# A change to a kernel

A Trainium2 kernel in Tile for eight cores. Each change is traced through the code before it is run; then its result is given, and at the end why.

## The reference

~~~python
import math
import jax, jax.numpy as jnp
from jax import lax
import numpy as np
D_MODEL = 1024
BATCH = 1
SEQ = 512
DEPTH = 1
DEC_BATCH = 1
DEC_SEQ = 1024
PAST_LEN = 128
MIX_WIDTH = D_MODEL
HEAD_DIM = 64
N_HEADS = 8
N_KV = 2
GROUP = N_HEADS // N_KV
ATTN_WIDTH = N_HEADS * HEAD_DIM
CONV_CH = MIX_WIDTH - ATTN_WIDTH
CONV_K = 31
WINDOW = 128
BLOCK = 128
N_BUCKETS = 32
MAX_DISTANCE = 128
D_FF = 2816
FFN_CONV_K = 3
PROJ_WIDTH = ATTN_WIDTH + 2 * N_KV * HEAD_DIM + 2 * CONV_CH
EPS = 1e-6
NEG = -1e30
kernel_name = "hybrid_bidir_window_gqa_conformer_convffn"
def _rmsnorm(x, g):
    x32 = x.astype(jnp.float32)
    y = x32 * lax.rsqrt(jnp.mean(x32 * x32, axis=-1, keepdims=True) + EPS)
    return (y * g.astype(jnp.float32)).astype(x.dtype)
def _layernorm(x, g, b):
    x32 = x.astype(jnp.float32)
    mu = jnp.mean(x32, axis=-1, keepdims=True)
    xc = x32 - mu
    y = xc * lax.rsqrt(jnp.mean(xc * xc, axis=-1, keepdims=True) + EPS)
    return (y * g.astype(jnp.float32) + b.astype(jnp.float32)).astype(x.dtype)
def _dwconv(x, w, b):
    k = w.shape[0]
    pad = (k - 1) // 2
    y = lax.conv_general_dilated(
        x, w[:, None, :].astype(x.dtype), window_strides=(1,), padding=[(pad, pad)],
        dimension_numbers=("NWC", "WIO", "NWC"), feature_group_count=x.shape[-1])
    return y + b.astype(x.dtype)
def _t5_buckets(rel):
    nb = N_BUCKETS // 2
    ret = (rel > 0).astype(jnp.int32) * nb
    n = jnp.abs(rel)
    max_exact = nb // 2
    nf = jnp.maximum(n, 1).astype(jnp.float32)
    large = max_exact + (jnp.log(nf / max_exact) / math.log(MAX_DISTANCE / max_exact)
                         * (nb - max_exact)).astype(jnp.int32)
    large = jnp.minimum(large, nb - 1)
    return ret + jnp.where(n < max_exact, n, large)
def _band_bias(rel_bias):
    qi = jnp.arange(BLOCK, dtype=jnp.int32)[:, None]
    kj = jnp.arange(3 * BLOCK, dtype=jnp.int32)[None, :] - BLOCK
    rel = kj - qi
    vals = rel_bias.astype(jnp.float32)[_t5_buckets(rel)]
    vals = jnp.transpose(vals, (2, 0, 1)).reshape(N_KV, GROUP, BLOCK, 3 * BLOCK)
    band = jnp.abs(rel) <= WINDOW
    return vals, band
def _band_blocks(t, nb):
    b = t.shape[0]
    tp = jnp.pad(t, ((0, 0), (BLOCK, BLOCK), (0, 0), (0, 0))).reshape(b, nb + 2, BLOCK, N_KV, HEAD_DIM)
    return jnp.concatenate([tp[:, :-2], tp[:, 1:-1], tp[:, 2:]], axis=2)
def _window_attn(q, k, v, bias, band, sink):
    b, s, _ = q.shape
    nb = s // BLOCK
    qb = q.reshape(b, nb, BLOCK, N_KV, GROUP, HEAD_DIM)
    kb = _band_blocks(k.reshape(b, s, N_KV, HEAD_DIM), nb)
    vb = _band_blocks(v.reshape(b, s, N_KV, HEAD_DIM), nb)
    kpos = jnp.arange(nb)[:, None] * BLOCK + jnp.arange(3 * BLOCK)[None, :] - BLOCK
    kvalid = (kpos >= 0) & (kpos < s)
    mask = band[None] & kvalid[:, None, :]
    sc = jnp.einsum("bnqhgd,bnkhd->bnhgqk", qb, kb,
                    preferred_element_type=jnp.float32) * (HEAD_DIM ** -0.5)
    sc = sc + bias[None, None]
    sc = jnp.where(mask[None, :, None, None], sc, NEG)
    sk = sink.astype(jnp.float32).reshape(N_KV, GROUP, 1, 1)
    m = jnp.maximum(jnp.max(sc, axis=-1, keepdims=True), sk)
    p = jnp.exp(sc - m)
    denom = jnp.sum(p, axis=-1, keepdims=True) + jnp.exp(sk - m)
    p = (p / denom).astype(v.dtype)
    o = jnp.einsum("bnhgqk,bnkhd->bnqhgd", p, vb)
    return o.reshape(b, s, ATTN_WIDTH)
def _trunk(x, bias, band, norm_attn_g, w_in, attn_sink, conv_dw_w, conv_dw_b, conv_ln_g,
           conv_ln_b, w_out, norm_ffn_g, w_up, ffn_dw_w, ffn_dw_b, w_down, norm_final_g):
    kv_w = N_KV * HEAD_DIM
    for l in range(DEPTH):
        h = _rmsnorm(x, norm_attn_g[l])
        z = h @ w_in[l]
        q = z[..., :ATTN_WIDTH]
        k = z[..., ATTN_WIDTH:ATTN_WIDTH + kv_w]
        v = z[..., ATTN_WIDTH + kv_w:ATTN_WIDTH + 2 * kv_w]
        c0 = ATTN_WIDTH + 2 * kv_w
        ca = z[..., c0:c0 + CONV_CH]
        cb = z[..., c0 + CONV_CH:]
        a_out = _window_attn(q, k, v, bias, band, attn_sink[l])
        c = ca * jax.nn.sigmoid(cb)
        c = _dwconv(c, conv_dw_w[l], conv_dw_b[l])
        c = jax.nn.silu(_layernorm(c, conv_ln_g[l], conv_ln_b[l]))
        x = x + jnp.concatenate([a_out, c], axis=-1) @ w_out[l]
        h = _rmsnorm(x, norm_ffn_g[l])
        u = _dwconv(h @ w_up[l], ffn_dw_w[l], ffn_dw_b[l])
        x = x + (jax.nn.silu(u[..., :D_FF]) * u[..., D_FF:]) @ w_down[l]
    return _rmsnorm(x, norm_final_g)
def setup_float32(seed: int = 0) -> dict:
    key = jax.random.key(0)
    ks = jax.random.split(key, 20)
    f32 = jnp.float32
    nrm = lambda k, shape, scale: jax.random.normal(k, shape, f32) * scale
    return {
        "x_prompt": nrm(ks[0], (BATCH, SEQ, D_MODEL), 1.0),
        "x_sample": nrm(ks[1], (DEC_BATCH, DEC_SEQ, D_MODEL), 1.0),
        "rel_bias": nrm(ks[2], (N_BUCKETS, N_HEADS), 0.5),
        "norm_attn_g": 1.0 + nrm(ks[3], (DEPTH, D_MODEL), 0.02),
        "w_in": nrm(ks[4], (DEPTH, D_MODEL, PROJ_WIDTH), D_MODEL ** -0.5),
        "attn_sink": nrm(ks[5], (DEPTH, N_HEADS), 0.5),
        "conv_dw_w": nrm(ks[6], (DEPTH, CONV_K, CONV_CH), CONV_K ** -0.5),
        "conv_dw_b": nrm(ks[7], (DEPTH, CONV_CH), 0.02),
        "conv_ln_g": 1.0 + nrm(ks[8], (DEPTH, CONV_CH), 0.02),
        "conv_ln_b": nrm(ks[9], (DEPTH, CONV_CH), 0.02),
        "w_out": nrm(ks[10], (DEPTH, MIX_WIDTH, D_MODEL), MIX_WIDTH ** -0.5),
        "norm_ffn_g": 1.0 + nrm(ks[11], (DEPTH, D_MODEL), 0.02),
        "w_up": nrm(ks[12], (DEPTH, D_MODEL, 2 * D_FF), D_MODEL ** -0.5),
        "ffn_dw_w": nrm(ks[13], (DEPTH, FFN_CONV_K, 2 * D_FF), FFN_CONV_K ** -0.5),
        "ffn_dw_b": nrm(ks[14], (DEPTH, 2 * D_FF), 0.02),
        "w_down": nrm(ks[15], (DEPTH, D_FF, D_MODEL), D_FF ** -0.5),
        "norm_final_g": 1.0 + nrm(ks[16], (D_MODEL,), 0.02),
    }
def reference_float32(x_prompt, x_sample, rel_bias, norm_attn_g, w_in, attn_sink, conv_dw_w, conv_dw_b,
              conv_ln_g, conv_ln_b, w_out, norm_ffn_g, w_up, ffn_dw_w, ffn_dw_b, w_down,
              norm_final_g):
    bias, band = _band_bias(rel_bias)
    y_prompt = _trunk(x_prompt, bias, band, norm_attn_g, w_in, attn_sink, conv_dw_w, conv_dw_b,
                      conv_ln_g, conv_ln_b, w_out, norm_ffn_g, w_up, ffn_dw_w, ffn_dw_b, w_down,
                      norm_final_g)
    y_sample = _trunk(x_sample, bias, band, norm_attn_g, w_in, attn_sink, conv_dw_w, conv_dw_b,
                      conv_ln_g, conv_ln_b, w_out, norm_ffn_g, w_up, ffn_dw_w, ffn_dw_b, w_down,
                      norm_final_g)
    return (y_prompt, y_sample)
_drawn_inputs = setup_float32
def setup_float32(seed=0):
    import zlib
    import numpy as np
    out = dict(_drawn_inputs(seed))
    spreads = {}
    factors = {'norm_attn_g': 5.847,
     'attn_sink': 8.0,
     'conv_dw_b': 13.579,
     'conv_ln_g': 20.672,
     'conv_ln_b': 20.55,
     'norm_ffn_g': 10.892,
     'ffn_dw_b': 11.234,
     'norm_final_g': 23.557}
    for name, (base, spread) in spreads.items():
        noise = np.random.default_rng([zlib.crc32(name.encode()), seed]).standard_normal(out[name].shape)
        drawn = base * np.exp(spread * noise) if base else spread * noise
        out[name] = __import__('jax').numpy.asarray(drawn.astype(out[name].dtype))
    for name, factor in factors.items():
        out[name] = (out[name] * factor).astype(out[name].dtype)
    return out
def setup_inputs():
    return {k: jnp.asarray(v).astype(jnp.bfloat16) for k, v in setup_float32(0).items()}
def reference(**inputs):
    out = reference_float32(**{k: v.astype(jnp.float32) for k, v in inputs.items()})
    return jax.tree.map(lambda v: v.astype(jnp.bfloat16), out)
~~~

## The kernel

This version passes the check below.

~~~python
import math
import numpy as np
import ml_dtypes
import concourse.bass as bass
import concourse.tile as tile
from concourse import mybir
from concourse.libnrt import PhysicalAddress, logical_to_physical_core_id
from concourse.replica_groups import get_dma_mask_from_physical
F32 = mybir.dt.float32
BF = mybir.dt.bfloat16
ALU = mybir.AluOpType
ACTF = mybir.ActivationFunctionType
AX = mybir.AxisListType
ENG = mybir.EngineType
NB = ml_dtypes.bfloat16
D = 1024
NCORE = 8
OWN = 192
HALO = 129
WIN = OWN + 2 * HALO
NT = 4
TR = [128, 128, 128, WIN - 384]
NQ = OWN + 2
DFF = 2816
NF = DFF // 128
EPS = 1e-6
NEG = -1e30
SEQ_EDGES = (0, 512, 1536)
NSEG = 198
PIECES = ((0, 64), (64, 64), (128, 32), (160, 32))
def input_shard_spec():
    return {}
def _seq(tok):
    tok = np.asarray(tok)
    return (tok >= 0).astype(int) + (tok >= 512).astype(int) + (tok >= 1536).astype(int)
def _buckets(rel):
    nb = 16
    ret = (rel > 0).astype(np.int32) * nb
    n = np.abs(rel)
    me = nb // 2
    nf = np.maximum(n, 1).astype(np.float32)
    large = me + (
        np.log(nf / np.float32(me)) / np.float32(math.log(128 / me)) * np.float32(nb - me)
    ).astype(np.int32)
    large = np.minimum(large, nb - 1)
    return ret + np.where(n < me, n, large)
def _tables():
    t = {}
    ident = np.eye(128, dtype=np.float32)
    rev = ident[:, ::-1]
    m32 = (np.arange(128)[:, None] % 32 == np.arange(32)[None, :]).astype(np.float32)
    t["cst"] = np.concatenate([ident, rev, m32], 1).astype(NB)
    p = np.arange(128)
    t["pair"] = np.concatenate([p[:, None] % n == p[None, :] % n for n in (64, 32)], 1).astype(np.float32)
    rel = np.arange(512) - 255
    oh = np.zeros((33, 512), np.float32)
    oh[_buckets(rel), np.arange(512)] = 1.0
    oh[32] = np.where(np.abs(rel) <= 128, 0.0, NEG)
    t["oh"] = oh.astype(NB)
    sel = np.zeros((31, 4, 8), np.float32)
    for k in range(31):
        sel[k, k % 4, k // 4] = 0.5
    t["sel"] = sel.reshape(31, 32).astype(NB)
    am = np.zeros((NCORE, 128, 706), np.float32)
    cm = np.zeros((NCORE, 256 + NSEG), np.float32)
    for r in range(NCORE):
        a, b = OWN * r, OWN * r + 128
        p = np.arange(128)
        q1 = _seq(a - 1 + 127 - p)[:, None]
        k1 = _seq(a - 129 + np.arange(384))[None, :]
        q2 = _seq(a + 127 + 65 - p[:66])[:, None]
        k2 = _seq(a - 1 + np.arange(322))[None, :]
        am[r, :, :384] = np.where(q1 == k1, 0.0, NEG)
        am[r, :66, 384:] = np.where(q2 == k2, 0.0, NEG)
        cm[r, :160] = _seq(a - 16 + np.arange(160)) == _seq(a)
        cm[r, 160:256] = _seq(b - 15 + np.arange(96)) == _seq(b)
        for s in range(3):
            ref = _seq(a) if s < 2 else _seq(b)
            cm[r, 256 + 66 * s : 256 + 66 * s + 66] = _seq(a - 1 + 64 * s + np.arange(66)) == ref
    t["am"] = am.astype(NB)
    t["cm"] = cm.astype(NB)
    t["z"] = np.zeros((128, D), np.float32).astype(NB)
    return t
def _pieces(r):
    out = []
    w = 0
    while w < WIN:
        g = OWN * r - HALO + w
        end = min(WIN, (w // 128 + 1) * 128)
        if g < 0:
            src, row, n = 2, 0, -g
        elif g < 512:
            src, row, n = 0, g, 512 - g
        elif g < 1536:
            src, row, n = 1, g - 512, 1536 - g
        else:
            src, row, n = 2, 0, WIN
        n = min(n, end - w)
        out.append((w // 128, w % 128, n, src, row))
        w += n
    return out
def send_to_rank0(tc, cc, sem, gat, y):
    for arm in tc.SwitchCoreId([ENG.Pool], n=256):
        r = arm.logical % NCORE
        base = arm.logical - r
        phys = [logical_to_physical_core_id(base + i, arm.node_id_4) for i in range(NCORE)]
        if r:
            to = PhysicalAddress.from_phys(phys[0], node_id=arm.node_id_4)
            mask = get_dma_mask_from_physical(phys[r], phys[0])
            cc.remote_dma(gat[r], y, remote_sem=sem, pid=to.pnc, routing_id=to.rid, dma_engine_mask=mask)
        else:
            total = sum(bin(get_dma_mask_from_physical(phys[i], phys[0])).count("1") for i in range(1, NCORE))
            cc.wait_inc(sem, total, acquire=[gat[:]])
def kernel(tc, ins, outs):
    nc = tc.nc
    V, S, G, T, SY = nc.vector, nc.scalar, nc.gpsimd, nc.tensor, nc.sync
    tab = {k: nc.inline_tensor(v, name=f"tab_{k}") for k, v in _tables().items()}
    w_in, w_out, w_up, w_dn = ins["w_in"], ins["w_out"], ins["w_up"], ins["w_down"]
    with (
        tc.sbuf_pool(name="wts", bufs=1) as wp,
        tc.sbuf_pool(name="cst", bufs=1) as cp,
        tc.sbuf_pool(name="act", bufs=1) as ap_,
        tc.sbuf_pool(name="wup", bufs=5) as up_,
        tc.psum_pool(name="ps", bufs=1) as pp,
        tc.tile_pool(name="dr", bufs=1, space=bass.MemoryType.DRAM) as dp,
    ):
        def mm_tile(shape, dt=F32, name="mm"):
            return pp.tile(shape, dt, tag="mm", bufs=4, name=name)
        def s_tile(shape, name="s"):
            return pp.tile(shape, F32, tag="s", bufs=4, name=name)
        sq_done = []
        def rsqrt(dst, src, scale=1.0):
            n = src.shape[0]
            sq_done[:] = [S.activation(dst, src, ACTF.Sqrt, scale=scale, bias=epst[0:n, :])]
            V.reciprocal(dst, dst)
        gat = [nc.dram_tensor(f"gat{i}", (NCORE, 128, n * D // 128), BF) for i, (t0, n) in enumerate(PIECES)]
        xt = [ap_.tile([128, D], BF, name=f"xt{t}") for t in range(NT)]
        am = ap_.tile([128, 706], BF, name="am")
        cmk = cp.tile([128, 256 + NSEG], BF, name="cmk")
        rows1 = cp.tile([8, 128], BF, name="rows1")
        cst = cp.tile([128, 288], BF, name="cst")
        ident, rev, m32 = cst[:, 0:128], cst[:, 128:256], cst[:, 256:288]
        epst = cp.tile([128, 1], F32, name="epst")
        V.memset(epst[:], EPS)
        epst2 = cp.tile([128, 1], F32, name="epst2")
        half = cp.tile([128, 1], F32, name="half")
        V.memset(half[:], -0.5)
        rb = cp.tile([33, 8], BF, name="rb")
        V.memset(rb[:], 1.0)
        oh = cp.tile([33, 512], BF, name="oh")
        G.dma_start(out=rb[0:32, :], in_=ins["rel_bias"][:, :])
        G.dma_start(out=oh[:], in_=tab["oh"][:, :])
        srcs = [ins["x_prompt"], ins["x_sample"]]
        def load_x(e, tt):
            for arm in tc.SwitchCoreId([ENG.SP, ENG.Activation], n=256):
                for t, p0, n, src, row in _pieces(arm.logical % 8):
                    if t == tt:
                        s = tab["z"][0:n, :] if src == 2 else srcs[src][0, row : row + n, :]
                        e.dma_start(out=xt[t][p0 : p0 + n, :], in_=s)
        with tc.manual_schedule(engines={ENG.Activation}):
            S.dma_start(out=cst[:], in_=tab["cst"][:, :])
            S.dma_start(out=rows1[:], in_=ins["norm_attn_g"][0].rearrange("(m p) -> m p", p=128))
            load_x(S, 2)
            load_x(S, 3)
            S.activation(epst2[:], epst[:], ACTF.Sqrt)
        cw = cp.tile([31, 512], BF, name="cw")
        G.dma_start(out=cw[:], in_=ins["conv_dw_w"][0])
        sel = cp.tile([31, 32], BF, name="sel")
        G.dma_start(out=sel[:], in_=tab["sel"][:, :])
        snk = cp.tile([128, 8], BF, name="snk")
        G.dma_start(out=snk[:], in_=ins["attn_sink"][0:1, :].to_broadcast([128, 8]))
        rows = cp.tile([88, 3, 128], BF, name="rows")
        G.dma_start(out=rows[8:16, 0, :], in_=ins["norm_ffn_g"][0].rearrange("(m p) -> m p", p=128))
        G.dma_start(out=rows[16:20, 0, :], in_=ins["conv_dw_b"][0].rearrange("(m p) -> m p", p=128))
        G.dma_start(out=rows[20:24, 0, :], in_=ins["conv_ln_g"][0].rearrange("(m p) -> m p", p=128))
        G.dma_start(out=rows[24:28, 0, :], in_=ins["conv_ln_b"][0].rearrange("(m p) -> m p", p=128))
        G.dma_start(out=rows[0:8, 0, :], in_=ins["norm_ffn_g"][0].rearrange("(m p) -> m p", p=128))
        G.dma_start(out=rows[0:88, 1, :], in_=ins["ffn_dw_w"][0, 0:2].rearrange("k (m p) -> (k m) p", p=128))
        G.dma_start(out=rows[0:44, 2, :], in_=ins["ffn_dw_w"][0, 2].rearrange("(m p) -> m p", p=128))
        G.dma_start(out=rows[44:88, 2, :], in_=ins["ffn_dw_b"][0].rearrange("(m p) -> m p", p=128))
        wi = wp.tile([128, 8, 1792], BF, name="wi", offset=0)
        wo = wp.tile([128, 8, D], BF, name="wo", offset=28672)
        wd = wp.tile([128, NF, D], BF, name="wd", offset=0)
        wi_src = w_in[0].rearrange("(k p) n -> p k n", p=128)
        wo_src = w_out[0].rearrange("(m p) n -> p m n", p=128)
        wu = []
        wu_src = w_up[0].rearrange("(k p) (h n) -> p k h n", p=128, h=2)
        wd_src = w_dn[0].rearrange("(f p) n -> p f n", p=128)
        bm1 = ap_.tile([128, 8, 384], BF, name="bm1")
        bm2 = ap_.tile([128, 8, 322], BF, name="bm2")
        c2 = ap_.tile([128, 1028], BF, name="c2")
        V.memset(c2[:, 1024:1028], 0.0)
        X4 = ap_.tile([128, 4, 1024], BF, name="X4", tag="X4")
        def load_wi(k0, k1, c0, c1):
            SY.dma_start(out=wi[:, k0:k1, c0:c1], in_=wi_src[:, k0:k1, c0:c1])
        def load_shifts():
            for j in range(4):
                for s in range(4):
                    (SY, G)[s % 2].dma_start(out=X4[32 * s : 32 * s + 32, j, :], in_=c2[32 * j : 32 * j + 32, s : s + 1024])
        def load_rest():
            for i in range(NF // 2):
                wt = up_.tile([128, 8, 2, 256], BF, name="wu")
                for h in range(2):
                    SY.dma_start(out=wt[:, :, h, :], in_=wu_src[:, :, h, 256 * i : 256 * i + 256])
                wu.append(wt)
            for f0, f1 in ((0, 7), (7, 14), (14, 22)):
                SY.dma_start(out=wd[:, f0:f1, :], in_=wd_src[:, f0:f1, :])
            SY.dma_start(out=pairf[:], in_=tab["pair"][:, :])
            for h in range(2):
                SY.dma_start(out=gfB[64 * h : 64 * h + 64, :], in_=ins["norm_final_g"][512 * h : 512 * h + 512].unsqueeze(0).to_broadcast([64, 512]))
            for h in range(4):
                SY.dma_start(out=gfC[32 * h : 32 * h + 32, :], in_=ins["norm_final_g"][256 * h : 256 * h + 256].unsqueeze(0).to_broadcast([32, 256]))
        gfB = cp.tile([128, 512], BF, name="gfB")
        gfC = cp.tile([128, 256], BF, name="gfC")
        pairf = cp.tile([128, 256], F32, name="pairf")
        sched = tc.manual_schedule(engines={ENG.SP})
        sched.__enter__()
        load_x(SY, 1)
        load_x(SY, 0)
        load_wi(0, 4, 0, 512)
        load_wi(4, 8, 0, 512)
        onesf = cp.tile([128, 128], F32, name="onesf")
        V.memset(onesf[:], 1.0)
        o1024 = cp.tile([128, 128], BF, name="o1024")
        V.memset(o1024[:], 1.0 / 1024)
        o512 = cp.tile([128, 128], BF, name="o512")
        V.memset(o512[:], 1.0 / 512)
        wz = cp.tile([128, 512], BF, name="wz")
        V.memset(wz[:], 0.0)
        wps = s_tile([128, 512], name="wps")
        for i in range(8):
            T.matmul(wps[:], lhsT=wz[:, 0:128], rhs=wz[:], start=True, stop=True)
        g1 = cp.tile([128, 8], F32, name="g1")
        tg = mm_tile([128, 8], BF, name="tg")
        T.transpose(tg[:], rows1[:], ident[0:8, 0:8])
        V.tensor_copy(g1[:], tg[:])
        pT = mm_tile([8, 512], name="pT")
        T.matmul(pT[:], lhsT=rb[:], rhs=oh[:], start=True, stop=True)
        tb = cp.tile([8, 512], BF, name="tb")
        V.tensor_copy(tb[:], pT[:])
        tbd = dp.tile([8, 512], BF, name="tbd")
        full = tbd[:, :]
        SY.dma_start(out=tbd[:, :], in_=tb[:])
        load_wi(0, 8, 512, 768)
        load_wi(0, 8, 1280, 1536)
        SY.dma_start(out=bm1[:], in_=bass.AP(tensor=full.tensor, offset=full.offset, ap=[[1, 128], [512, 8], [1, 384]]))
        load_wi(0, 8, 768, 1024)
        for arm in tc.SwitchCoreId([ENG.SP], n=256):
            SY.dma_start(out=am[:], in_=tab["am"][arm.logical % 8])
            SY.dma_start(out=cmk[:], in_=tab["cm"][arm.logical % 8 : arm.logical % 8 + 1, :].to_broadcast([128, 256 + NSEG]))
        load_wi(0, 8, 1536, 1792)
        load_wi(0, 8, 1024, 1280)
        SY.dma_start(out=bm2[0:66], in_=bass.AP(tensor=full.tensor, offset=full.offset + 62, ap=[[1, 66], [512, 8], [1, 322]]))
        SY.dma_start(out=wo[:, 0:4, :], in_=wo_src[:, 0:4, :])
        ss = ap_.tile([128, NT], F32, name="ss")
        junk = ap_.tile([128, D], BF, name="junk")
        junk2 = ap_.tile([128, D], BF, name="junk2", tag="brev")
        V.memset(ss[:], 1.0)
        hT = ap_.tile([128, 8, WIN], BF, name="hT")
        for t in (1, 2, 0, 3):
            n = TR[t]
            if t == 1:
                V.tensor_tensor_reduce(junk2[0:n, :], xt[t][0:n, :], xt[t][0:n, :], scale=1.0, scalar=0.0, op0=ALU.mult, op1=ALU.add, accum_out=ss[0:n, t : t + 1])
            else:
                S.activation(junk[0:n, :], xt[t][0:n, :], ACTF.Square, accum_out=ss[0:n, t : t + 1])
            pt = mm_tile([128, 8, 128], BF, name="xT")
            for k in range(8):
                T.transpose(pt[:, k, 0:n], xt[t][0:n, 128 * k : 128 * k + 128], ident[0:n, 0:n])
            V.tensor_tensor(
                hT[:, :, 128 * t : 128 * t + n], pt[:, :, 0:n],
                g1[:].unsqueeze(2).to_broadcast([128, 8, n]), ALU.mult,
            )
        rs1 = ap_.tile([128, NT], F32, name="rs1")
        rsqrt(rs1[:], ss[:], 1.0 / D)
        rsB = ap_.tile([128, WIN], F32, name="rsB")
        pr = s_tile([128, WIN], name="pr")
        dg = ap_.tile([128, NT, 128], F32, name="dg")
        for t in range(NT):
            n = TR[t]
            V.tensor_scalar(dg[0:n, t, 0:n], ident[0:n, 0:n], rs1[0:n, t : t + 1], None, ALU.mult)
            T.matmul(pr[:, 128 * t : 128 * t + n], lhsT=onesf[0:n, :], rhs=dg[0:n, t, 0:n], start=True, stop=True)
        V.tensor_copy(rsB[:], pr[:])
        W4 = ap_.tile([128, 128, 32], BF, name="W4")
        wv = mm_tile([128, 128], name="wv")
        for s in range(4):
            for g in range(16):
                T.matmul(wv[32 * s : 32 * s + 32, 8 * g : 8 * g + 8], lhsT=cw[0:31, 32 * g : 32 * g + 32], rhs=sel[:, 8 * s : 8 * s + 8], start=True, stop=True)
        wvs = cp.tile([128, 128], BF, name="wvs")
        V.tensor_copy(wvs[:], wv[:])
        for i in range(4):
            G.tensor_tensor(
                W4[:, 32 * i : 32 * i + 32],
                wvs[:, 32 * i : 32 * i + 32].unsqueeze(2).to_broadcast([128, 32, 32]),
                m32.unsqueeze(1).to_broadcast([128, 32, 32]),
                ALU.mult,
            )
        qT = ap_.tile([128, 4, NQ], BF, name="qT")
        def back(t, n):
            return bass.AP(tensor=t.tensor, offset=t.offset + n - 1, ap=[list(t.ap[0]), [-1, n]])
        pqs = []
        for g in range(4):
            pq = mm_tile([128, NQ], name="pq")
            pqs.append(pq)
            for k in range(8):
                for v in range(2):
                    c = 256 * v + 64 * g
                    T.matmul(pq[64 * v : 64 * v + 64, :], lhsT=wi[:, k, c : c + 64], rhs=hT[:, k, 128 : 128 + NQ], start=k == 0, stop=k == 7)
        for g in range(4):
            pq = pqs[g]
            V.scalar_tensor_tensor(back(qT[:, g, :], NQ), pq[:], 0.125, rsB[:, 128 : 128 + NQ], ALU.mult, ALU.mult)
        kT = ap_.tile([128, WIN], BF, name="kT")
        pk = mm_tile([128, WIN], name="pk")
        for k in range(8):
            T.matmul(pk[:], lhsT=wi[:, k, 512:640], rhs=hT[:, k, :], start=k == 0, stop=k == 7)
        kT_done = V.tensor_tensor(kT[:], pk[:], rsB[:], ALU.mult)
        vs = ap_.tile([128, NT, 128], BF, name="vs")
        for t in range(NT):
            n = TR[t]
            pv = mm_tile([128, 128], name="pv")
            for k in range(8):
                T.matmul(pv[0:n, :], lhsT=hT[:, k, 128 * t : 128 * t + n], rhs=wi[:, k, 640:768], start=k == 0, stop=k == 7)
            S.activation(vs[0:n, t, :], pv[0:n, :], ACTF.Copy, scale=rs1[0:n, t : t + 1])
        vec = cp.tile([128, 28], F32, name="vec")
        fw = cp.tile([128, 2, 88], F32, name="fw")
        tv = mm_tile([128, 3, 88], BF, name="tv")
        for i, n in ((0, 28), (1, 88), (2, 88)):
            T.transpose(tv[:, i, 0:n], rows[0:n, i, :], ident[0:n, 0:n])
        V.tensor_copy(vec[:], tv[:, 0, 0:28])
        V.tensor_copy(fw[:], tv[:, 1:3, :])
        g2, cvb, lng, lnb = vec[:, 8:16], vec[:, 16:20], vec[:, 20:24], vec[:, 24:28]
        snkn = cp.tile([128, 8], F32, name="snkn")
        with tc.issue_after(kT_done.ins):
            V.tensor_scalar(snkn[:], snk[:], -1.0, None, ALU.mult)
            V.tensor_tensor(bm1[:], bm1[:], am[:, 0:384].unsqueeze(1).to_broadcast([128, 8, 384]), ALU.add)
        G.tensor_tensor(bm2[0:66], bm2[0:66], am[0:66, 384:706].unsqueeze(1).to_broadcast([66, 8, 322]), ALU.add)
        mixT = ap_.tile([128, 8, NQ], BF, name="mixT")
        nm = [ap_.tile([128, 8], F32, name=f"nm{i}") for i in range(2)]
        sm = [ap_.tile([128, 8], F32, name=f"sm{i}") for i in range(2)]
        es = [ap_.tile([128, 8], F32, name=f"es{i}") for i in range(2)]
        units = ((128, 66, 0, 384, bm1), (66, 0, 128, 322, bm2))
        Ps = {}
        def scores(u, g):
            nq, j0, k0, nk, bm = units[u]
            pss = [s_tile([128, 512]) for _ in range(2)]
            for v in range(2):
                T.matmul(pss[v][0:nq, 0:nk], lhsT=qT[64 * v : 64 * v + 64, g, j0 : j0 + nq], rhs=kT[64 * v : 64 * v + 64, k0 : k0 + nk], start=True, stop=True)
            for v in range(2):
                h = 4 * v + g
                sr = ap_.tile([128, 384], F32, name="sr", bufs=4)
                V.tensor_tensor_reduce(
                    sr[0:nq, 0:nk], pss[v][0:nq, 0:nk], bm[0:nq, h, 0:nk], scale=-1.0, scalar=snkn[0:nq, h : h + 1],
                    op0=ALU.add, op1=ALU.min, accum_out=nm[u][0:nq, h : h + 1],
                )
                P = ap_.tile([128, 384], BF, name="P", bufs=10)
                S.activation(P[0:nq, 0:nk], sr[0:nq, 0:nk], ACTF.Exp, scale=-1.0, bias=nm[u][0:nq, h : h + 1], accum_out=sm[u][0:nq, h : h + 1])
                Ps[u, h] = P
        es1_done = []
        def denominators(u):
            nq = units[u][0]
            V.tensor_tensor(es[u][0:nq, :], nm[u][0:nq, :], snkn[0:nq, :], ALU.subtract)
            es1_done[:] = [S.activation(es[u][0:nq, :], es[u][0:nq, :], ACTF.Exp)]
            V.tensor_tensor(sm[u][0:nq, :], sm[u][0:nq, :], es[u][0:nq, :], ALU.add)
            V.reciprocal(sm[u][0:nq, :], sm[u][0:nq, :])
        PTs = {}
        def transposes(u, g):
            nq, j0, k0, nk, bm = units[u]
            pt = mm_tile([128, 3, 2, 128], BF, name="ptp")
            PT = ap_.tile([128, 3, 2, 128], BF, name="PT", bufs=4)
            for v in range(2):
                for c in range(3):
                    kc = min(128, nk - 128 * c)
                    T.transpose(pt[0:kc, c, v, 0:nq], Ps[u, 4 * v + g][0:nq, 128 * c : 128 * c + kc], ident[0:nq, 0:nq])
            if g % 2 == 0:
                V.tensor_copy(PT[:, 0:2, :, 0:nq], pt[:, 0:2, :, 0:nq])
                V.tensor_copy(PT[0:kc, 2, :, 0:nq], pt[0:kc, 2, :, 0:nq])
            else:
                S.copy(PT[:, 0:2, :, 0:nq], pt[:, 0:2, :, 0:nq])
                S.copy(PT[0:kc, 2, :, 0:nq], pt[0:kc, 2, :, 0:nq])
            PTs[u, g] = PT
        def values(u):
            nq, j0, k0, nk, bm = units[u]
            po = mm_tile([128, 8, 64], name="po")
            for g in range(4):
                for v in range(2):
                    h = 4 * v + g
                    for c in range(3):
                        kc = min(128, nk - 128 * c)
                        T.matmul(po[0:nq, h, :], lhsT=PTs[u, g][0:kc, c, v, 0:nq], rhs=vs[0:kc, k0 // 128 + c, 64 * v : 64 * v + 64], start=c == 0, stop=c == 2)
            o = ap_.tile([128, 8, 64], BF, name="o", bufs=2)
            V.tensor_tensor(o[0:nq], po[0:nq], sm[u][0:nq, :].unsqueeze(2).to_broadcast([nq, 8, 64]), ALU.mult)
            pm_ = mm_tile([128, 4, 128], name="pmx")
            for m in range(4):
                T.matmul(pm_[:, m, 0:nq], lhsT=o[0:nq, 2 * m : 2 * m + 2, :].rearrange("p a d -> p (a d)"), rhs=rev[0:nq, 128 - nq : 128], start=True, stop=True)
            q0 = 0 if u == 0 else 128
            S.copy(mixT[:, 0:4, q0 : q0 + nq], pm_[:, :, 0:nq])
        C0 = 113
        def glu(ct):
            pcb = mm_tile([128, 225], name="pcb")
            for k in range(8):
                T.matmul(pcb[:], lhsT=wi[:, k, 1280 + 128 * ct : 1408 + 128 * ct], rhs=hT[:, k, C0 : C0 + 225], start=k == 0, stop=k == 7)
            pca = mm_tile([128, 225], name="pca")
            for k in range(8):
                T.matmul(pca[:], lhsT=wi[:, k, 768 + 128 * ct : 896 + 128 * ct], rhs=hT[:, k, C0 : C0 + 225], start=k == 0, stop=k == 7)
            cb = ap_.tile([128, 225], BF, name="cb", bufs=2)
            V.tensor_tensor(cb[:], pcb[:], rsB[:, C0 : C0 + 225], ALU.mult)
            S.activation(cb[:], cb[:], ACTF.Tanh, scale=0.5)
            ca = ap_.tile([128, 225], BF, name="ca", bufs=2)
            V.tensor_tensor(ca[:], pca[:], rsB[:, C0 : C0 + 225], ALU.mult)
            cg = ap_.tile([128, 225], BF, name="cg", bufs=2)
            V.scalar_tensor_tensor(cg[:], cb[:], 1.0, ca[:], ALU.add, ALU.mult)
            G.tensor_tensor(c2[:, 256 * ct : 256 * ct + 160], cg[:, 0:160], cmk[:, 0:160], ALU.mult)
            G.tensor_tensor(c2[:, 256 * ct + 160 : 256 * ct + 256], cg[:, 129:225], cmk[:, 160:256], ALU.mult)
        cT = ap_.tile([128, 4, NQ], BF, name="cT")
        def conv(ct):
            pc = mm_tile([128, NQ], name="pc")
            for lo, n, x0 in ((0, 129, 0), (129, 65, 160)):
                for i in range(8):
                    for j in range(4):
                        g = 4 * ct + j
                        T.matmul(pc[32 * j : 32 * j + 32, lo : lo + n], lhsT=W4[:, 8 * g + i, :], rhs=X4[:, j, 256 * ct + x0 + 4 * i : 256 * ct + x0 + 4 * i + n], start=i == 0, stop=i == 7)
            S.activation(cT[:, ct, :], pc[:], ACTF.Identity, bias=cvb[:, ct : ct + 1])
        glu(0)
        scores(0, 0)
        glu(1)
        scores(0, 1)
        glu(2)
        scores(0, 2)
        glu(3)
        load_shifts()
        SY.dma_start(out=wo[:, 4:8, :], in_=wo_src[:, 4:8, :])
        load_rest()
        sched.__exit__(None, None, None)
        scores(0, 3)
        denominators(0)
        for g in range(4):
            transposes(0, g)
        values(0)
        for g in range(4):
            scores(1, g)
        for ct in range(4):
            conv(ct)
        pm = s_tile([128, NQ], name="pm")
        for ct in range(4):
            T.matmul(pm[:], lhsT=o512[:], rhs=cT[:, ct, :], start=ct == 0, stop=ct == 3)
        xc = ap_.tile([128, 4, NQ], F32, name="xc", tag="brev")
        V.tensor_tensor(xc[:], cT[:], pm[:].unsqueeze(1).to_broadcast([128, 4, NQ]), ALU.subtract)
        sq = ap_.tile([128, 4, NQ], BF, name="sq")
        S.activation(sq[:], xc[:], ACTF.Square)
        pvv = s_tile([128, NQ], name="pvv")
        for ct in range(4):
            T.matmul(pvv[:], lhsT=o512[:], rhs=sq[:, ct, :], start=ct == 0, stop=ct == 3)
        denominators(1)
        with tc.issue_after(es1_done[0].ins):
            S.activation(epst2[:], epst[:], ACTF.Sqrt)
        for g in range(4):
            transposes(1, g)
        values(1)
        rl = ap_.tile([128, NQ], F32, name="rl")
        rsqrt(rl[:], pvv[:])
        with tc.issue_after(sq_done[0].ins):
            S.activation(epst2[:], epst[:], ACTF.Silu)
        for ct in range(4):
            yc = ap_.tile([128, NQ], BF, name="yc", bufs=2)
            V.tensor_tensor(yc[:], xc[:, ct, :], rl[:], ALU.mult)
            ln_done = S.activation(mixT[:, 4 + ct, :], yc[:], ACTF.Silu, scale=lng[:, ct : ct + 1], bias=lnb[:, ct : ct + 1])
        x2T = ap_.tile([128, 8, NQ], BF, name="x2T")
        q2 = ap_.tile([128, 8, NQ], BF, name="q2")
        rs2 = ap_.tile([128, NQ], F32, name="rs2")
        rsM = ap_.tile([128, 3, 66], F32, name="rsM")
        h2 = ap_.tile([128, 8, 3, 66], BF, name="h2")
        def segs(t, s0, ns):
            return bass.AP(tensor=t.tensor, offset=t.offset + 64 * s0, ap=[list(t.ap[0]), [64, ns], [1, 66]])
        halves = ((0, 130, 0, 2), (130, NQ, 2, 1))
        pyA = [s_tile([128, 2, 256], name="py") for _ in range(4)]
        pyB = [mm_tile([128, 4, 128], name="pyb") for _ in range(2)]
        pys = ([t[:, i, 0:130] for t in pyA for i in range(2)], [t[:, i, 0:64] for t in pyB for i in range(4)])
        def out_attn(c, k):
            lo, hi, s0, ns = halves[c]
            py = pys[c][k]
            first = k % (2 if c == 0 else 4) == 0
            if c == 0:
                T.matmul(py[:, 0:128], lhsT=xt[1][:, 128 * k : 128 * k + 128], rhs=ident, start=first, stop=False, skip_group_check=True)
                T.matmul(py[:, 128:130], lhsT=xt[2][0:66, 128 * k : 128 * k + 128], rhs=ident[0:66, 0:2], start=False, stop=False, skip_group_check=True)
            else:
                T.matmul(py, lhsT=xt[2][0:66, 128 * k : 128 * k + 128], rhs=ident[0:66, 2:66], start=first, stop=False, skip_group_check=True)
            for m in range(4):
                T.matmul(py, lhsT=wo[:, m, 128 * k : 128 * k + 128], rhs=mixT[:, m, lo:hi], start=False, stop=False, skip_group_check=True)
        def out_conv(c, k):
            lo, hi, s0, ns = halves[c]
            py = pys[c][k]
            for m in range(4, 8):
                T.matmul(py, lhsT=wo[:, m, 128 * k : 128 * k + 128], rhs=mixT[:, m, lo:hi], start=False, stop=m == 7, skip_group_check=True)
            nb = (2, 4)[c]
            if k % nb == nb - 1:
                k0 = k + 1 - nb
                src = (pyA, pyB)[c][k // nb][:, :, 0 : hi - lo]
                S.activation(q2[:, k0 : k + 1, lo:hi], src, ACTF.Square)
                V.tensor_copy(x2T[:, k0 : k + 1, lo:hi], src)
        def ffn_norm(c):
            lo, hi, s0, ns = halves[c]
            pms = mm_tile([128, 130], name="pms")
            for k in range(8):
                T.matmul(pms[:, 0 : hi - lo], lhsT=o1024[:], rhs=q2[:, k, lo:hi], start=k == 0, stop=k == 7)
            rsqrt(rs2[:, lo:hi], pms[:, 0 : hi - lo])
            V.tensor_tensor(rsM[:, s0 : s0 + ns], segs(rs2[:], s0, ns), cmk[:, 256 + 66 * s0 : 256 + 66 * (s0 + ns)].rearrange("p (s t) -> p s t", t=66), ALU.mult)
            for k in range(8):
                V.scalar_tensor_tensor(h2[:, k, s0 : s0 + ns], segs(x2T[:, k, :], s0, ns), g2[:, k : k + 1], rsM[:, s0 : s0 + ns], ALU.mult, ALU.mult)
        for k in range(8):
            out_attn(0, k)
        with tc.issue_after(ln_done.ins):
            S.activation(epst2[:], epst[:], ACTF.Sqrt)
        for k in range(8):
            out_conv(0, k)
        for kb in range(2):
            for k in range(4 * kb, 4 * kb + 4):
                out_attn(1, k)
            for k in range(4 * kb, 4 * kb + 4):
                out_conv(1, k)
        ffn_norm(0)
        ffn_norm(1)
        with tc.issue_after(sq_done[0].ins):
            S.activation(epst2[:], epst[:], ACTF.Silu)
        aT = ap_.tile([128, NF, OWN], BF, name="aT", tag="X4")
        def up(fs):
            pus = {(f, h): (mm_tile, s_tile)[h]([128, 3, 66], name="pu") for f in fs for h in range(2)}
            for s0, s1 in ((0, 2), (2, 3)) if len(fs) > 1 else ((0, 3),):
                for k in range(8):
                    for (f, h), pu in pus.items():
                        c0 = 128 * (f % 2)
                        T.matmul(pu[:, s0:s1], lhsT=wu[f // 2][:, k, h, c0 : c0 + 128], rhs=h2[:, k, s0:s1], start=k == 0, stop=k == 7)
            for f in fs:
                us = []
                for h in range(2):
                    pu = pus[f, h]
                    m = 22 * h + f
                    u = ap_.tile([128, 3, 64], BF, name=f"u{h}", bufs=6)
                    S.activation(u[:], pu[:, :, 1:65], ACTF.Identity, scale=fw[:, 0, 44 + m : 45 + m], bias=fw[:, 1, 44 + m : 45 + m])
                    V.scalar_tensor_tensor(u[:], pu[:, :, 0:64], fw[:, 0, m : m + 1], u[:], ALU.mult, ALU.add)
                    V.scalar_tensor_tensor(u[:], pu[:, :, 2:66], fw[:, 1, m : m + 1], u[:], ALU.mult, ALU.add)
                    us.append(u)
                S.activation(us[0][:], us[0][:], ACTF.Silu)
                G.tensor_tensor(aT[:, f, :].rearrange("p (s t) -> p s t", s=3), us[0][:], us[1][:], ALU.mult)
        up((0, 1, 2))
        for f in range(3, NF):
            up((f,))
        o0, o1 = outs[0][0], outs[1][0]
        def rows_of(out, row, nr, n, c0, w):
            full = out[:, :]
            return bass.AP(tensor=full.tensor, offset=full.offset + row * D + c0, ap=[[OWN * D, nr], [D, n], [1, w]])
        with tc.collective(replica_groups=[list(range(NCORE))], shared_outs=[g[:] for g in gat], sems=len(PIECES)) as cc:
            cc.wait_entry_barrier(synchronizes=[g[:] for g in gat])
            for c, (t0, n) in enumerate(PIECES):
                nd = 128 // n
                w = D // nd
                last = c == len(PIECES) - 1
                pd = s_tile([128, 512], name="pd")
                for f in range(NF):
                    for h in range(nd):
                        T.matmul(pd[n * h : n * h + n, 0:w], lhsT=aT[:, f, t0 : t0 + n], rhs=wd[:, f, w * h : w * h + w], start=f == 0, stop=f == NF - 1)
                        if f == 0:
                            for k in range(w // 128):
                                T.matmul(pd[n * h : n * h + n, 128 * k : 128 * k + 128], lhsT=x2T[:, h * (w // 128) + k, 1 + t0 : 1 + t0 + n], rhs=ident, start=False, stop=False)
                sB = ap_.tile([128, 1], F32, name="sB", bufs=4)
                S.activation(junk[:, 0:w], pd[:, 0:w], ACTF.Square, scale=1.0 / 32, accum_out=sB[:])
                psB = mm_tile([128, 1], name="psB")
                pc0 = 0 if n == 64 else 128
                T.matmul(psB[:], lhsT=pairf[:, pc0 : pc0 + 128], rhs=sB[:], start=True, stop=True)
                rB = ap_.tile([128, 1], F32, name="rB", bufs=4)
                rsqrt(rB[:], psB[:])
                y = ap_.tile([128, 512], BF, name="y", bufs=4)
                gf = gfB if n == 64 else gfC
                V.scalar_tensor_tensor(y[:, 0:w], pd[:, 0:w], rB[:], gf[:, 0:w], ALU.mult, ALU.mult)
                send_to_rank0(tc, cc, cc.sems[c], gat[c], y[:, 0:w])
                for arm in tc.SwitchCoreId([ENG.SP] + ([ENG.Activation, ENG.Pool] if last else []), n=256):
                    if arm.logical % 8 == 0:
                        es_ = [SY, S, G] if last else [SY]
                        SY.dma_start(out=gat[c][0], in_=y[:, 0:w])
                        nr = 3 if t0 < 128 else 2
                        i = 0
                        for h in range(nd):
                            src = gat[c][:, n * h : n * h + n, :]
                            es_[i % len(es_)].dma_start(out=rows_of(o1, nr * OWN + t0 - 512, 8 - nr, n, w * h, w), in_=src[nr:8])
                            es_[(i + 1) % len(es_)].dma_start(out=rows_of(o0, t0, nr, n, w * h, w), in_=src[0:nr])
                            i += 2
~~~

## The check

Each version is built for the chip and then run in the instruction-level simulator with its race detector on. The run must end, and the outputs must be finite and agree with the reference within bounds. A version can fail by a data race, a semaphore race, a deadlock, NaN or inf, wrong values, a read of memory that it has not written, or a refusal by the build. The simulator fills memory that was never written with NaN and refuses most reads of bytes that still belong to an earlier tile. Tile gives a tile its slot at its first write; tiles of one tag take their slots in the order in which the code first writes them, while other ready work may be reordered; a deadlock over slots is found when the kernel is built.

## Change 1, to the kernel above

~~~diff
--- before.py
+++ after.py
@@ -99,7 +99,7 @@
         out.append((w // 128, w % 128, n, src, row))
         w += n
     return out
-def send_to_rank0(tc, cc, sem, gat, y):
+def send_to_rank0(tc, cc, sem, gat, y, w):
     for arm in tc.SwitchCoreId([ENG.Pool], n=256):
         r = arm.logical % NCORE
         base = arm.logical - r
@@ -107,7 +107,7 @@
         if r:
             to = PhysicalAddress.from_phys(phys[0], node_id=arm.node_id_4)
             mask = get_dma_mask_from_physical(phys[r], phys[0])
-            cc.remote_dma(gat[r], y, remote_sem=sem, pid=to.pnc, routing_id=to.rid, dma_engine_mask=mask)
+            cc.remote_dma(gat[r].rearrange("n (h w) -> h n w", w=w), y, remote_sem=sem, pid=to.pnc, routing_id=to.rid, dma_engine_mask=mask)
         else:
             total = sum(bin(get_dma_mask_from_physical(phys[i], phys[0])).count("1") for i in range(1, NCORE))
             cc.wait_inc(sem, total, acquire=[gat[:]])
@@ -133,7 +133,7 @@
             n = src.shape[0]
             sq_done[:] = [S.activation(dst, src, ACTF.Sqrt, scale=scale, bias=epst[0:n, :])]
             V.reciprocal(dst, dst)
-        gat = [nc.dram_tensor(f"gat{i}", (NCORE, 128, n * D // 128), BF) for i, (t0, n) in enumerate(PIECES)]
+        gat = [nc.dram_tensor(f"gat{i}", (NCORE, n, D), BF) for i, (t0, n) in enumerate(PIECES)]
         xt = [ap_.tile([128, D], BF, name=f"xt{t}") for t in range(NT)]
         am = ap_.tile([128, 706], BF, name="am")
         cmk = cp.tile([128, 256 + NSEG], BF, name="cmk")
@@ -544,9 +544,9 @@
         for f in range(3, NF):
             up((f,))
         o0, o1 = outs[0][0], outs[1][0]
-        def rows_of(out, row, nr, n, c0, w):
+        def rows_of(out, row, nr, n):
             full = out[:, :]
-            return bass.AP(tensor=full.tensor, offset=full.offset + row * D + c0, ap=[[OWN * D, nr], [D, n], [1, w]])
+            return bass.AP(tensor=full.tensor, offset=full.offset + row * D, ap=[[OWN * D, nr], [1, n * D]])
         with tc.collective(replica_groups=[list(range(NCORE))], shared_outs=[g[:] for g in gat], sems=len(PIECES)) as cc:
             cc.wait_entry_barrier(synchronizes=[g[:] for g in gat])
             for c, (t0, n) in enumerate(PIECES):
@@ -570,15 +570,9 @@
                 y = ap_.tile([128, 512], BF, name="y", bufs=4)
                 gf = gfB if n == 64 else gfC
                 V.scalar_tensor_tensor(y[:, 0:w], pd[:, 0:w], rB[:], gf[:, 0:w], ALU.mult, ALU.mult)
-                send_to_rank0(tc, cc, cc.sems[c], gat[c], y[:, 0:w])
-                for arm in tc.SwitchCoreId([ENG.SP] + ([ENG.Activation, ENG.Pool] if last else []), n=256):
-                    if arm.logical % 8 == 0:
-                        es_ = [SY, S, G] if last else [SY]
-                        SY.dma_start(out=gat[c][0], in_=y[:, 0:w])
-                        nr = 3 if t0 < 128 else 2
-                        i = 0
-                        for h in range(nd):
-                            src = gat[c][:, n * h : n * h + n, :]
-                            es_[i % len(es_)].dma_start(out=rows_of(o1, nr * OWN + t0 - 512, 8 - nr, n, w * h, w), in_=src[nr:8])
-                            es_[(i + 1) % len(es_)].dma_start(out=rows_of(o0, t0, nr, n, w * h, w), in_=src[0:nr])
-                            i += 2
+                yv = y[:, 0:w]
+                SY.dma_start(out=bass.AP(tensor=o0[:, :].tensor, offset=o0[:, :].offset + t0 * D, ap=[[w, nd], [D, n], [1, w]]), in_=yv)
+                send_to_rank0(tc, cc, cc.sems[c], gat[c], yv, w)
+                nr = 3 if t0 < 128 else 2
+                SY.dma_start(out=rows_of(o1, nr * OWN + t0 - 512, 8 - nr, n), in_=gat[c][nr:8])
+                (S if last else SY).dma_start(out=rows_of(o0, OWN + t0, nr - 1, n), in_=gat[c][1:nr])
~~~

### Trace

1. The diff, in order.
 - `send_to_rank0` gains `w`.
 - The `remote_dma` destination becomes `gat[r].rearrange("n (h w) -> h n w", w=w)`; the semaphore, mask and `wait_inc` total stay.
 - `gat[i]` changes from `(8, 128, n*D//128)` to `(8, n, D)`, the same byte count.
 - `rows_of` drops `c0, w` and yields `[[OWN*D, nr], [1, n*D]]`.
 - The `SwitchCoreId` block on SP (plus Activation and Pool for the last piece), with its test `arm.logical % 8 == 0`, is removed.
 - In its place: an unguarded SP store of `y` into `o0`, the send, an SP copy `gat[c][nr:8]` to `o1`, and a copy `gat[c][1:nr]` to `o0` from SP (Activation for the last piece).
 - No pool tag, PSUM bank or semaphore count changes.

2. Layout of the sent rows. The matmuls write `pd[n * h : n * h + n, 0:w]`, so partition `p = n*h + i` holds token `t0+i`, columns `w*h .. w*h+w-1`.
 - Piece 0: n = 64, nd = 2, w = 512. Partition 70 is h = 1, i = 6, and flat order of the view `h n w` places it at row 6, column 512.
 - Piece 3: n = 32, nd = 4, w = 256. Partition 127 is h = 3, i = 31, and lands at row 31, columns 768 to 1023.
 - Does `w` divide the row? 1024/512 = 2 and 1024/256 = 4, so `(h w)` splits evenly. The bytes of `gat[r]` become `[n, D]` token rows, as the later reads expect.

3. Is an operand illegal through its rank? `yv` is `[128, w]`, and the new `o0` destination is `[nd, n, w]`; the element counts are 65536 and 65536 for piece 0, 32768 and 32768 for piece 3. `gat[c][nr:8]` is `[5, 64, 1024]` against `[5, 65536]`, again equal. The SBUF side stays a plain partition-first pattern, so the several-dimensional walk is on DRAM only. That avoids the DMA page's warning about later dimensions stepping partitions. Whether the builder balances unequal ranks is not in the printed lines, so a refusal stays possible but unproved. The run of 65536 elements is 128 KiB and divides by powers of two.

4. Rows of the outputs on rank 0.
 - Piece 0 (t0 = 0, n = 64): nr = 3. `o1` starts at row 3*192 + 0 - 512 = 64 for ranks 3 to 7; the last rank starts at 64 + 4*192 = 832 and ends at 895. `o0` gets rows 0 to 63 from `yv`, and rows 192 and 384 onward from `gat[c][1:3]`, ending at 447.
 - Piece 1 (t0 = 64): `o1` starts at 128, last rows 896 to 959; `o0` rows 64, 256 and 448 onward, the last ending at 511.
 - Piece 2 (t0 = 128, n = 32): nr = 2. `o1` starts at 384 + 128 - 512 = 0 for six ranks, the last 960 to 991; `o0` row 128 from `yv` and row 320 from `gat[c][1:2]`.
 - Piece 3 (t0 = 160): `o1` starts at 32, the last ending at 1023; `o0` rows 160 and 352.
 All rows are in bounds and written once, so rank 0's addressing closes.

5. Does rank 0 read `gat[c][0]`, whose writer `SY.dma_start(out=gat[c][0], in_=y[:, 0:w])` is gone? The new reads start at index 1: `gat[c][1:nr]` and `gat[c][nr:8]`. Slot 0 is never read. Its data reaches `o0` straight from `yv`, so the removed write has no remaining reader.

6. Is rank 0's read ordered after the arrivals? `cc.wait_inc(sem, total, acquire=[gat[:]])` remains on the Pool arm of rank 0. It acquires the whole piece, and the reads of `gat[c]` are traced after it. Each piece has its own `cc.sems[c]`, so no other piece can fill the count. The Trainium skill's DMA page says a software-generated DMA posts from all of its engines whatever the shape; the changed destination shape gives no ground for a smaller count, and the total comes from the masks on both sides as before. No semaphore race follows.

7. Own rows and reuse of `y`. The SP store reads `yv` after the `scalar_tensor_tensor` that writes it; `remote_dma` also only reads it. With `bufs=4` and four pieces no slot of `y` is reused. The two `o0` stores of a piece touch disjoint rows (0 to 63 against 192 to 255 and 384 to 447). These points close.

8. Who executes the new copies? The old body stood under `if arm.logical % 8 == 0`, so only rank 0 emitted it. The new lines
 `SY.dma_start(out=rows_of(o1, ...), in_=gat[c][nr:8])` and
 `(S if last else SY).dma_start(out=rows_of(o0, ...), in_=gat[c][1:nr])`
 stand outside every arm, so all eight cores run them.

9. Who writes `gat` on rank 5 before its first read? Its only mention in the `if r:` arm is as the destination of `cc.remote_dma(gat[r]..., pid=to.pnc, ...)`, where `to` is built from `phys[0]`. Those bytes land in rank 0's copy. The `else` arm with its wait is rank 0's only, and no other core sends to rank 5. Its local `gat[0]` is never written, neither slot 5 nor slots 1 to 7. Could the local buffer be the same memory as rank 0's? If it were, ranks 1 to 7 would need no remote address, and they would read it without any wait for the other senders, which would be a race instead.

10. What does rank 5 then do at piece 0? It reads `gat[0][3:8]`, 5 * 65536 elements of unwritten DRAM, and copies them to its own `o1`; then `gat[0][1:3]` to its `o0`. The memory holds the NaN fill. The previous code left the outputs of ranks 1 to 7 unwritten and passed, so their outputs are evidently not compared; NaN arriving there would not by itself disturb rank 0's result. The read itself is still one of memory that this core has not written, which the check counts as a failure. If the simulator lets a copy move the fill silently, the version could still pass.

11. Removed waits. The old block carried no explicit wait beyond its tracked dependencies, and the entry barrier `cc.wait_entry_barrier` is kept before the loop. No circular wait appears: ranks 1 to 7 never wait for arrivals, and rank 0's wait depends only on their sends.

12. Weighing. Rank 0's layout, ranges and ordering hold. The fault is that the rank guard disappeared: on ranks 1 to 7 every piece, from piece 0 on and on every schedule, reads a local `gat` that only rank 0 ever receives. Second comes a refusal over unequal ranks of DMA operands, which would be met earlier but is not shown. Third is the chance that a copy of the fill into unchecked outputs goes unnoticed. The forecast is a read of never-written memory.

Verdict before the run: it reads memory that it has not written, or goes out of bounds (chance of passing: 42 in 100).

### Result

The version produced NaN or inf.

~~~text
concourse.bass_interp.WorkerFailure: Worker process crashed during simulation: 2 (exit code 1), 3 (exit code 1), 4 (exit code 1), 5 (exit code 1), 6 (exit code 1), 7 (exit code 1), 8 (exit code 1)
Worker 2 raised bass_rust.NonfiniteError: gat0 has 327680 nan elements, 100%
(The other workers' errors are in this exception's `raised`, and on stderr.)
~~~

## Trying a fix

Steps 8 to 10 found this fault. The message's 327680 elements of `gat0`, 100% nan, are 5 * 64 * 1024, the slice `gat[0][3:8]`. A repair can restore the rank guard; the store of `yv` dropped it too.

~~~diff
--- before.py
+++ after.py
@@ -572,7 +572,9 @@
                 V.scalar_tensor_tensor(y[:, 0:w], pd[:, 0:w], rB[:], gf[:, 0:w], ALU.mult, ALU.mult)
                 yv = y[:, 0:w]
-                SY.dma_start(out=bass.AP(tensor=o0[:, :].tensor, offset=o0[:, :].offset + t0 * D, ap=[[w, nd], [D, n], [1, w]]), in_=yv)
                 send_to_rank0(tc, cc, cc.sems[c], gat[c], yv, w)
                 nr = 3 if t0 < 128 else 2
-                SY.dma_start(out=rows_of(o1, nr * OWN + t0 - 512, 8 - nr, n), in_=gat[c][nr:8])
-                (S if last else SY).dma_start(out=rows_of(o0, OWN + t0, nr - 1, n), in_=gat[c][1:nr])
+                for arm in tc.SwitchCoreId([ENG.SP] + ([ENG.Activation] if last else []), n=256):
+                    if arm.logical % 8 == 0:
+                        SY.dma_start(out=bass.AP(tensor=o0[:, :].tensor, offset=o0[:, :].offset + t0 * D, ap=[[w, nd], [D, n], [1, w]]), in_=yv)
+                        SY.dma_start(out=rows_of(o1, nr * OWN + t0 - 512, 8 - nr, n), in_=gat[c][nr:8])
+                        (S if last else SY).dma_start(out=rows_of(o0, OWN + t0, nr - 1, n), in_=gat[c][1:nr])
~~~

Only rank 0 now reads `gat[c]`, after the count that `wait_inc` acquires, and it reads only slots 1 to 7, which the sends fill. The switch names every engine used inside it, as the original did. What remains is a fault on rank 0 that the seven crashes hid, in the rearranged remote destination or the long rows; the arithmetic of both holds, so this weighs little. Chance of passing: 90 in 100.

The patched version passed the check.

The run confirms that the check passes once ranks 1 to 7 no longer copy from `gat`; the patched version was not run on a chip. The patch cures the fault and keeps the whole-row copies. It gives up the issue of rank 0's `yv` store before the send. That store reads only written data, so its guard was not needed for this fault.

## Why change 1 failed

The check's rule decides the case: DRAM that was never written holds NaN. The wait that `acquire` sets up supplies no data on a core that receives nothing. Before the change `if arm.logical % 8 == 0` kept the copies on rank 0.

On a chip ranks 1 to 7 would copy stale bytes into outputs that are evidently not compared, since the kernel before the change passes with them unwritten, so only the checker objects; a chip was not run.

The trace in hindsight. The forecast's cause was right, but the fault is reported as NaN rather than as a refused read. Steps 8 and 9 decided it: the guard is gone and only rank 0 receives.

Step 11's "ranks 1 to 7 never wait for arrivals" holds, but it leaves out a wait: the copies stand after the join and wait for the largest total. The join pads that count on those ranks, so the wait needs no arrival, and the step's conclusion of no circular wait stands. Step 9's "without any wait for the other senders", about aliased memory, holds: the padded wait is met without any of the senders and orders none of their writes.

Step 10's doubt whether a copy moves the fill silently is settled: it does not. Step 3 left operand ranks open, resting on unseen builder behaviour; the patched version keeps those accesses, so they build.

To carry over. When a per-core guard around copies from a gather buffer is removed, check on each core who fills the local buffer: on a core that receives nothing and whose arm has no `wait_inc`, a padded wait after a join is met without any sender and supplies no data.
